# A change to a kernel

A Trainium2 kernel in Tile for eight cores. Each change is traced through the code before it is run; then its result is given, and at the end why.

## The inputs

From the reference program:

~~~python
D_MODEL = 1024
BATCH = 1
SEQ = 1024
DEPTH = 1
CHUNK = 64
N_MIXERS = 2
D_FF = 2816
N_Q_HEADS = 16
N_KV_HEADS = 4
HEAD_DIM = 64
GQA_GROUP = N_Q_HEADS // N_KV_HEADS
Q_DIM = N_Q_HEADS * HEAD_DIM
KV_DIM = N_KV_HEADS * HEAD_DIM
QKV_DIM = Q_DIM + 2 * KV_DIM
WINDOW = 128
WINDOW_CHUNKS = WINDOW // CHUNK
N_PREV_CHUNKS = WINDOW_CHUNKS - 1
KEY_SPAN = WINDOW_CHUNKS * CHUNK
EXPAND = 2
D_INNER = EXPAND * D_MODEL
SSM_HEAD_DIM = 64
SSM_HEADS = D_INNER // SSM_HEAD_DIM
SSM_GROUPS = 8
HEADS_PER_GROUP = SSM_HEADS // SSM_GROUPS
D_STATE = 128
CONV_WIDTH = 4
CONV_DIM = D_INNER + 2 * SSM_GROUPS * D_STATE
IN_PROJ_DIM = D_INNER + CONV_DIM + SSM_HEADS
DT_MIN = 0.001
DT_MAX = 0.1
NORM_EPS = 1e-6
kernel_name = "hybrid_swa_sink_mamba2_macaron"
~~~

The reference program's inputs, by name, type and shape, before any split over the cores:

~~~text
x: bfloat16 [1, 1024, 1024]
ffn1_norm: bfloat16 [1, 1024]
ffn1_w_gate: bfloat16 [1, 1024, 2816]
ffn1_w_up: bfloat16 [1, 1024, 2816]
ffn1_w_down: bfloat16 [1, 2816, 1024]
mix_norm: bfloat16 [1, 1024]
ffn2_norm: bfloat16 [1, 1024]
ffn2_w_gate: bfloat16 [1, 1024, 2816]
ffn2_w_up: bfloat16 [1, 1024, 2816]
ffn2_w_down: bfloat16 [1, 2816, 1024]
attn_w_qkv: bfloat16 [1, 1024, 1536]
attn_b_qkv: bfloat16 [1, 1536]
attn_sinks: bfloat16 [1, 16]
attn_w_o: bfloat16 [1, 1024, 1024]
attn_b_o: bfloat16 [1, 1024]
ssm_w_in: bfloat16 [0, 1024, 6176]
ssm_conv_w: bfloat16 [0, 4, 4096]
ssm_conv_b: bfloat16 [0, 4096]
ssm_dt_bias: bfloat16 [0, 32]
ssm_a_log: bfloat16 [0, 32]
ssm_d: bfloat16 [0, 32]
ssm_norm: bfloat16 [0, 2048]
ssm_w_out: bfloat16 [0, 2048, 1024]
final_norm: bfloat16 [1024]
~~~

## The kernel

This version passes the check below.

~~~python
import numpy as np
import concourse.bass as bass
from concourse import mybir
from concourse.libnrt import (
    PhysicalAddress,
    get_dma_mask_from_physical,
    logical_to_physical_core_id,
)
F32 = mybir.dt.float32
F16 = mybir.dt.float16
BF16 = mybir.dt.bfloat16
ALU = mybir.AluOpType
ACTF = mybir.ActivationFunctionType
AX = mybir.AxisListType
POOL = mybir.EngineType.Pool
ORDERED = {POOL, mybir.EngineType.PE, mybir.EngineType.DVE, mybir.EngineType.Activation}
P = 128
D = 1024
KT = 8
FS = 1408
CH = [256, 384, 384, 384]
CH0 = [0, 256, 640, 1024]
NEG = -1.0e30
ASCALE = 1.0 / 16.0
def input_shard_spec():
    return {
        "ffn1_w_gate": (None, None, "hbm"),
        "ffn1_w_up": (None, None, "hbm"),
        "ffn1_w_down": (None, "hbm", None),
        "ffn2_w_gate": (None, None, "hbm"),
        "ffn2_w_up": (None, None, "hbm"),
        "ffn2_w_down": (None, "hbm", None),
        "attn_w_o": (None, "hbm", None),
        "attn_sinks": (None, "hbm"),
    }
def kernel(tc, ins, outs):
    nc = tc.nc
    out = outs[0]
    mask_np = np.zeros((8, 1), np.float32)
    mask_np[0:2] = NEG
    mask_dram = nc.inline_tensor(mask_np, name="first_chunk_mask")
    ident_dram = nc.inline_tensor(np.eye(P, dtype=np.float16), name="ident16")
    from contextlib import ExitStack
    with ExitStack() as es:
        cst = es.enter_context(tc.sbuf_pool(name="cst", bufs=1))
        wp = es.enter_context(tc.sbuf_pool(name="wp", bufs=1))
        ap = es.enter_context(tc.sbuf_pool(name="ap", bufs=1))
        sp = es.enter_context(tc.sbuf_pool(name="sp", bufs=2))
        sgp = es.enter_context(tc.sbuf_pool(name="sgp", bufs=4))
        acc = es.enter_context(tc.psum_pool(name="acc", bufs=6))
        yps = es.enter_context(tc.psum_pool(name="yps", bufs=1))
        es.enter_context(tc.manual_schedule(engines=ORDERED))
        ident = cst.tile([P, P], F16, name="ident")
        rows1 = cst.tile([8, P], BF16, name="rows1")
        nc.scalar.dma_start(out=rows1[:], in_=ins["ffn1_norm"][0].rearrange("(k p) -> k p", p=P))
        nc.scalar.dma_start(out=ident[:], in_=ident_dram[:])
        nc.scalar.preload_act_table(ACTF.Exp)
        stream = []
        def after(d, other, reason):
            tc.add_manual_dep(
                d.ins, other.ins.name, mybir.DependencyInfo(mybir.DependencyClass.Sync, mybir.DependencyReason.DATA), reason=reason
            )
        def wload(dst, src, depth=3, gate=None):
            d = nc.sync.dma_start(out=dst, in_=src)
            if len(stream) >= depth:
                after(d, stream[-depth], "short weight queue")
            if gate is not None:
                after(d, gate, "the exchange goes first")
            stream.append(d)
        pid_s = nc.sync.partition_id()
        x_sb = [ap.tile([P, D], BF16, name=f"x{b}") for b in range(2)]
        def load_x(b):
            nc.sync.dma_start(out=x_sb[b][:], in_=ins["x"][0][bass.ds((pid_s // 2) * P + b * 512, P), :])
        load_x(0)
        def load_gu(n, c, depth=3):
            wg = wp.tile([P, KT, CH[c]], BF16, name=f"wg_{n}_{c}", tag=f"wg{c}")
            wu = wp.tile([P, KT, CH[c]], BF16, name=f"wu_{n}_{c}", tag=f"wu{c}")
            ks = 4 if c == 0 else 2
            for k in range(0, KT, ks):
                for t, s in ((wg, "gate"), (wu, "up")):
                    src = ins[f"ffn{n}_w_{s}"][0].rearrange("(k p) f -> p k f", p=P)
                    wload(t[:, k : k + ks, :], src[:, k : k + ks, CH0[c] : CH0[c] + CH[c]], depth)
            if n == 1 and c == 0:
                load_x(1)
            return wg, wu
        def load_wd(n, depth=3):
            tiles = [wp.tile([P, 2 if f < 10 else 1, D], BF16, name=f"wd_{n}_{f}", tag=f"wd{f}") for f in range(0, 11, 2)]
            src = ins[f"ffn{n}_w_down"][0].rearrange("(k p) d -> p k d", p=P)
            for sl in H:
                for i, t in enumerate(tiles):
                    wload(t[:, :, sl], src[:, 2 * i : min(2 * i + 2, 11), sl], depth)
            return [tiles[f // 2][:, f % 2, :] for f in range(11)]
        H = [slice(0, 512), slice(512, 1024)]
        gu1 = [load_gu(1, c, 5) for c in range(4)]
        wd1 = load_wd(1, 5)
        hb_s = pid_s % 2
        wqkv = ins["attn_w_qkv"][0].rearrange("(k p) f -> p k f", p=P)
        wk = wp.tile([P, KT, P], BF16, name="wk")
        wv = wp.tile([P, KT, P], BF16, name="wv")
        wq = wp.tile([P, KT, 512], BF16, name="wq")
        wo = wp.tile([P, 4, D], BF16, name="wo")
        boB = cst.tile([P, D], BF16, name="boB")
        fnB = cst.tile([P, D], BF16, name="fnB")
        def load_attn(gate):
            wload(wv[:], wqkv[:, :, bass.ds(hb_s * 128 + 1280, 128)], gate=gate)
            wload(wk[:], wqkv[:, :, bass.ds(hb_s * 128 + 1024, 128)])
            for k in range(0, 8, 2):
                wload(wq[:, k : k + 2, :], wqkv[:, k : k + 2, bass.ds(hb_s * 512, 512)])
            wload(boB[:], ins["attn_b_o"][:, :].to_broadcast([P, D]))
            wosrc = ins["attn_w_o"][0].rearrange("(k p) d -> p k d", p=P)
            for k in range(4):
                wload(wo[:, k, :], wosrc[:, k, :])
        def load_ffn2():
            gu = [load_gu(2, c) for c in range(4)]
            wd = load_wd(2)
            wload(fnB[:], ins["final_norm"][None, :].to_broadcast([P, D]))
            return gu, wd
        ident_b = cst.tile([P, P], BF16, name="ident_b")
        nc.vector.tensor_copy(ident_b[:], ident[:])
        mhalf = cst.tile([P, 1], F32, name="mhalf")
        nc.vector.memset(mhalf[:], -0.5)
        cols = cst.tile([P, 32], F32, name="cols")
        cols1 = cst.tile([P, 8], F32, name="cols1")
        cols_ps = acc.tile([P, 32], BF16, name="cols_ps", tag="acc")
        nc.tensor.transpose(cols_ps[:, 0:8], rows1[:], ident_b[0:8, 0:8])
        nc.vector.tensor_copy(cols1[:], cols_ps[:, 0:8])
        rows = cst.tile([32, P], BF16, name="rows")
        bvB = cst.tile([P, P], BF16, name="bvB")
        sinkB = cst.tile([P, 8], BF16, name="sinkB")
        maskc = cst.tile([64, 1], F32, name="maskc")
        nsink = cst.tile([P, 8], F32, name="nsink")
        sinkf = cst.tile([P, 8], F32, name="sinkf")
        wkd = wp.tile([P, KT, 2, 2, 64], BF16, name="wkd")
        def load_consts():
            pid_g = nc.gpsimd.partition_id()
            hb_g = pid_g % 2
            bq = ins["attn_b_qkv"]
            nc.gpsimd.memset(rows[:], 0.0)
            nc.gpsimd.dma_start(out=rows[8:16, :], in_=ins["mix_norm"][0].rearrange("(k p) -> k p", p=P))
            nc.gpsimd.dma_start(out=rows[16:24, :], in_=ins["ffn2_norm"][0].rearrange("(k p) -> k p", p=P))
            nc.gpsimd.dma_start(out=rows[0:4, :], in_=bq[0][bass.ds(hb_g * 512, 512)].rearrange("(k p) -> k p", p=P))
            nc.gpsimd.dma_start(
                out=rows[4:6, :].rearrange("v (u d) -> v u d", u=2),
                in_=bq[0][bass.ds(hb_g * 128 + 1024, 128)].rearrange("(v d) -> v d", v=2).unsqueeze(1).to_broadcast([2, 2, 64]),
            )
            nc.gpsimd.dma_start(out=bvB[:], in_=bq[:, bass.ds(hb_g * 128 + 1280, 128)].to_broadcast([P, P]))
            nc.gpsimd.dma_start(out=sinkB[:], in_=ins["attn_sinks"][:, :].to_broadcast([P, 8]))
            nc.gpsimd.dma_start(out=maskc[:], in_=mask_dram[bass.ds(pid_g, 1), :].to_broadcast([64, 1]))
        def prep_consts():
            cps = acc.tile([P, 32], BF16, name="cps", tag="acc")
            nc.tensor.transpose(cps[:, 0:24], rows[0:24, :], ident_b[0:24, 0:24])
            nc.vector.tensor_copy(cols[:, 0:24], cps[:, 0:24])
            nc.vector.tensor_scalar(nsink[:], sinkB[:], -1.0, None, op0=ALU.mult)
            nc.vector.tensor_copy(sinkf[:], sinkB[:])
        def prep_wk():
            for dup in range(2):
                nc.vector.tensor_copy(wkd[:, :, :, dup, :], wk[:].rearrange("p k (v d) -> p k v d", v=2))
        def sumsq(x_t, halves=((0, 512), (512, 512))):
            ss = sp.tile([P, 2], F32, name="ss", tag="ss")
            for i, (a, n) in enumerate(halves):
                junk = sp.tile([P, n], F16, name="junk", tag="junk")
                nc.scalar.activation(junk[:], x_t[:, a : a + n], ACTF.Square, scale=1.0 / 32.0, accum_out=ss[:, i : i + 1])
            return ss
        def rstd_of(ss, n):
            r = sp.tile([P, 1], F32, name="rstd", tag="rstd")
            nc.gpsimd.tensor_scalar(ss[:, 0:1], ss[:, 0:1], 1e-6, None, op0=ALU.add)
            if n == 2:
                nc.gpsimd.tensor_tensor(ss[:, 0:1], ss[:, 0:1], ss[:, 1:2], op=ALU.add)
            nc.gpsimd.tensor_tensor(r[:], ss[:, 0:1], mhalf[:], op=ALU.pow)
            return r
        def normalize(x_t, r):
            hn = sp.tile([P, D], F16, name="hn", tag="hn")
            nc.vector.tensor_scalar(hn[:, 0:512], x_t[:, 0:512], r[:], None, op0=ALU.mult)
            nc.scalar.activation(hn[:, 512:1024], x_t[:, 512:1024], ACTF.Copy, scale=r[:])
            return hn
        def to_T(hn, wc, widx, dst):
            for a, n in ((0, 4), (4, 2), (6, 2)):
                tp = acc.tile([P, n, P], F16, name="tp", tag="acc")
                for k in range(n):
                    nc.tensor.transpose(tp[:, k, :], hn[:, (a + k) * P : (a + k + 1) * P], ident[:])
                if a < 6:
                    nc.vector.tensor_tensor(
                        dst[:, a : a + n, :], tp[:], wc[:, widx + a : widx + a + n].unsqueeze(2).to_broadcast([P, n, P]), op=ALU.mult
                    )
                else:
                    for k in range(n):
                        nc.scalar.activation(dst[:, a + k, :], tp[:, k, :], ACTF.Copy, scale=wc[:, widx + a + k : widx + a + k + 1])
        CI = [(c, fi) for c in range(4) for fi in range(CH[c] // P)]
        def gate_up(wgu, f, hT, act):
            c, fi = CI[f]
            gu = acc.tile([P, 2, P], F32, name="gu", tag="acc")
            for j, w in enumerate(wgu[c]):
                for k in range(KT):
                    nc.tensor.matmul(gu[:, j, :], w[:, k, fi * P : (fi + 1) * P], hT[:, k, :], start=(k == 0), stop=(k == KT - 1))
            th = sgp.tile([P, P], F32, name="th", tag="th")
            nc.scalar.activation(th[:], gu[:, 0, :], ACTF.Tanh, scale=0.5)
            vv = sgp.tile([P, P], F32, name="vv", tag="vv")
            nc.vector.scalar_tensor_tensor(vv[:], th[:], 1.0, gu[:, 0, :], op0=ALU.add, op1=ALU.mult)
            nc.vector.scalar_tensor_tensor(act[:, f, :], gu[:, 1, :], 0.5 * ASCALE, vv[:], op0=ALU.mult, op1=ALU.mult)
        def new_y():
            return [yps.tile([P, 512], F32, name=f"y{hf}", tag=f"y{hf}") for hf in range(2)]
        def down(y, hf, act, wd, fs=range(11)):
            for f in fs:
                nc.tensor.matmul(y[hf][:], act[:, f, :], wd[f][:, H[hf]], start=(f == 0), stop=(f == 10))
        class Exchange:
            def __init__(self, key, y, base, mul):
                self.key, self.y, self.base, self.mul = key, y, base, mul
                self.ys = sp.tile([P, D], F16, name="ys", tag="ys")
                self.xr = sp.tile([P, D], F32, name="xr", tag="xr")
                self.xn = ap.tile([P, D], F32, name="xn%d%d" % key, tag="x%d%d" % (key[0] % 2, key[1]))
                self.ss = sp.tile([P, 2], F32, name="ss", tag="ss")
            def evict(self, hf, eng):
                if eng is nc.scalar:
                    return nc.scalar.activation(self.ys[:, H[hf]], self.y[hf][:], ACTF.Copy)
                return nc.vector.tensor_copy(self.ys[:, H[hf]], self.y[hf][:])
            def send(self):
                dst = yrecv[self.key]
                for arm in arms():
                    pa = phys(arm, (arm.logical % 8) ^ 1)
                    for hf in range(2):
                        cc.remote_dma(
                            dst[:, H[hf]],
                            self.ys[:, H[hf]],
                            remote_sem=sem_y[self.key][hf],
                            pid=pa.pnc,
                            routing_id=pa.rid,
                            dma_engine_mask=mask_of(arm, pa),
                        )
            def base_add(self, hf):
                nc.vector.scalar_tensor_tensor(
                    self.xr[:, H[hf]], self.y[hf][:], self.mul, self.base[:, H[hf]], op0=ALU.mult, op1=ALU.add
                )
            def merge(self, hf):
                dst = yrecv[self.key]
                cc.wait_inc(sem_y[self.key][hf], 16, acquire=[dst[:, H[hf]]])
                nc.vector.scalar_tensor_tensor(
                    self.xn[:, H[hf]], dst[:, H[hf]], self.mul, self.xr[:, H[hf]], op0=ALU.mult, op1=ALU.add
                )
                junk = sp.tile([P, 512], F16, name="junk", tag="junk")
                nc.scalar.activation(junk[:], self.xn[:, H[hf]], ACTF.Square, scale=1.0 / 32.0, accum_out=self.ss[:, hf : hf + 1])
            def rstd(self):
                return rstd_of(self.ss, 2)
        MF = 0.5 / ASCALE
        hT1 = [ap.tile([P, KT, P], F16, name=f"hT1_{b}") for b in range(2)]
        act1 = [ap.tile([P, 11, P], F16, name=f"act1_{b}", tag=f"act{b}") for b in range(2)]
        r0 = rstd_of(sumsq(x_sb[0]), 2)
        hn0 = normalize(x_sb[0], r0)
        to_T(hn0, cols1, 0, hT1[0])
        r1 = rstd_of(sumsq(x_sb[1]), 2)
        gate_up(gu1, 0, hT1[0], act1[0])
        hn1 = normalize(x_sb[1], r1)
        gate_up(gu1, 1, hT1[0], act1[0])
        to_T(hn1, cols1, 0, hT1[1])
        load_consts()
        yrecv = {(s, b): ap.tile([P, D], F16, name=f"yr_{s}_{b}") for s in (1, 2, 3) for b in range(2)}
        hx_recv = [ap.tile([P, 3, P], F16, name=f"hx_recv{b}") for b in range(2)]
        hx_send = [ap.tile([P, 3, P], F16, name=f"hx_send{b}") for b in range(2)]
        gath = [ap.tile([P, 3, D], BF16, name=f"gath{b}") for b in range(2)]
        for b in range(2):
            nc.gpsimd.memset(hx_send[b][0:64, 2, :], 0.0)
            nc.gpsimd.memset(gath[b][:], 0.0)
        cc = es.enter_context(
            tc.collective(
                replica_groups=[list(range(8))],
                shared_outs=[t[:] for t in yrecv.values()] + [h[:] for h in hx_recv] + [g[:] for g in gath],
                sems=18,
            )
        )
        sem_y = {k: cc.sems[2 * i : 2 * i + 2] for i, k in enumerate(yrecv)}
        sem_h = cc.sems[12:14]
        sem_g = [[cc.sems[14]] * 3, cc.sems[15:18]]
        def phys(arm, r):
            base = arm.logical - arm.logical % 8
            return PhysicalAddress.from_phys(logical_to_physical_core_id(base + r, arm.node_id_4, trn_type="TRN2"))
        def mask_of(arm, pa):
            return get_dma_mask_from_physical(arm.pa.phys, pa.phys)
        def mask8(arm, pa):
            m = mask_of(arm, pa)
            return sum(1 << i for i in [i for i in range(16) if m >> i & 1][:8])
        def arms():
            return tc.SwitchCoreId([POOL], n=512)
        def halo_send(b):
            for arm in arms():
                rk = arm.logical % 8
                pa = phys(arm, (rk + 2) % 8)
                m = mask8(arm, pa)
                if rk < 6:
                    cc.remote_dma(hx_recv[b][:], hx_send[b][:], remote_sem=sem_h[b], pid=pa.pnc, routing_id=pa.rid, dma_engine_mask=m)
                elif b == 0:
                    for o in range(2):
                        cc.remote_dma(hx_recv[o][:], hx_send[0][:], remote_sem=sem_h[o], pid=pa.pnc, routing_id=pa.rid, dma_engine_mask=m)
        qT = [ap.tile([P, 4, P], F16, name=f"qT{b}") for b in range(2)]
        kT = [ap.tile([P, 2, 192], F16, name=f"kT{b}") for b in range(2)]
        vP = [[ap.tile([P, P], F16, name=f"vP{b}{i}") for i in range(2)] for b in range(2)]
        hT2 = [ap.tile([P, KT, P], F16, name=f"hT2_{b}") for b in range(2)]
        def kv(b):
            h = hT2[b]
            kp = [acc.tile([P, P], F32, name="kp", tag="acc") for v in range(2)]
            vp = acc.tile([P, P], F32, name="vp", tag="acc")
            for k in range(KT):
                nc.tensor.matmul(vp[:], h[:, k, :], wv[:, k, :], start=(k == 0), stop=(k == KT - 1))
            for v in range(2):
                for k in range(KT):
                    nc.tensor.matmul(kp[v][:], wkd[:, k, v], h[:, k, :], start=(k == 0), stop=(k == KT - 1))
            nc.vector.tensor_tensor(hx_send[b][64:128, 2, :], vp[64:128, :], bvB[64:128, :], op=ALU.add)
            nc.scalar.activation(kT[b][:, 0, 64:192], kp[0][:], ACTF.Identity, bias=cols[:, 4:5])
            nc.vector.tensor_scalar(kT[b][:, 1, 64:192], kp[1][:], cols[:, 5:6], None, op0=ALU.add)
            nc.scalar.activation(hx_send[b][:, 0:2, 0:64], kT[b][:, :, 128:192], ACTF.Copy)
            nc.scalar.activation(hx_send[b][:, 0:2, 64:128], kT[b][:, :, 128:192], ACTF.Copy)
            halo_send(b)
            nc.vector.tensor_tensor(vP[b][1][:], vp[:], bvB[:], op=ALU.add)
            nc.vector.tensor_tensor(vP[b][0][64:128, :], vp[0:64, :], bvB[0:64, :], op=ALU.add)
        def q_proj(b):
            h = hT2[b]
            for jp in range(2):
                qp = acc.tile([P, 2, P], F32, name="qp", tag="acc")
                for j in range(2):
                    for k in range(KT):
                        nc.tensor.matmul(
                            qp[:, j, :], wq[:, k, (2 * jp + j) * P : (2 * jp + j + 1) * P], h[:, k, :], start=(k == 0), stop=(k == KT - 1)
                        )
                for j in (2 * jp, 2 * jp + 1):
                    if jp == 0:
                        nc.scalar.activation(qT[b][:, j, :], qp[:, j, :], ACTF.Identity, bias=cols[:, j : j + 1])
                    else:
                        nc.vector.tensor_scalar(qT[b][:, j, :], qp[:, j - 2, :], cols[:, j : j + 1], None, op0=ALU.add)
        def halo_in(b):
            cc.wait_inc(sem_h[b], 8, acquire=[hx_recv[b][:]])
            nc.vector.tensor_copy(kT[b][:, :, 0:64], hx_recv[b][:, 0:2, 0:64])
            nc.vector.tensor_copy(vP[b][0][0:64, :], hx_recv[b][64:128, 2, :])
        def scores(b):
            sc = [acc.tile([P, 4, P], F32, name=f"sc{e}", tag="acc") for e in range(2)]
            for e in range(2):
                rs = slice(e * 64, e * 64 + 64)
                for jj in range(4):
                    for i in range(2):
                        nc.tensor.matmul(
                            sc[e][i * 64 : i * 64 + 64, jj, :],
                            qT[b][rs, jj, i * 64 : i * 64 + 64],
                            kT[b][rs, jj // 2, i * 64 : i * 64 + P],
                            start=True,
                            stop=True,
                        )
            return sc
        def softmax(b, sc):
            pr = sp.tile([P, 2, 4, P], F16, name="pr", tag="pr")
            mx, nm, sm, st, ri = (sp.tile([P, 2, 4], F32, name=n, tag=n) for n in ("mx", "nm", "sm", "st", "ri"))
            sk = [t[:].rearrange("p (j e) -> p e j", e=2) for t in (nsink, sinkf)]
            for e in range(2):
                if b == 0:
                    nc.vector.tensor_scalar(sc[e][0:64, :, 0:64], sc[e][0:64, :, 0:64], maskc[:], None, op0=ALU.add)
                nc.vector.tensor_reduce(mx[:, e, :], sc[e][:], axis=AX.X, op=ALU.max)
                nc.vector.scalar_tensor_tensor(nm[:, e], mx[:, e], -0.125, sk[0][:, e], op0=ALU.mult, op1=ALU.min)
                nc.vector.tensor_tensor(st[:, e], nm[:, e], sk[1][:, e], op=ALU.add)
            for e in range(2):
                nc.scalar.activation(st[:, e], st[:, e], ACTF.Exp)
                for jj in range(4):
                    nc.scalar.activation(
                        pr[:, e, jj, :], sc[e][:, jj, :], ACTF.Exp, bias=nm[:, e, jj : jj + 1], scale=0.125, accum_out=sm[:, e, jj : jj + 1]
                    )
            return pr, sm, st, ri
        def softmax_scale(sfx, e):
            pr, sm, st, ri = sfx
            nc.vector.tensor_tensor(ri[:, e], sm[:, e], st[:, e], op=ALU.add)
            nc.vector.reciprocal(ri[:, e], ri[:, e])
            for jj in range(4):
                nc.vector.tensor_scalar(pr[:, e, jj, :], pr[:, e, jj, :], ri[:, e, jj : jj + 1], None, op0=ALU.mult)
        def p_transpose(pr, pt, e):
            pt_ps = acc.tile([P, 4, P], F16, name="pt_ps", tag="acc")
            for jj in range(4):
                nc.tensor.transpose(pt_ps[:, jj, :], pr[:, e, jj, :], ident[:])
            if e == 0:
                nc.vector.tensor_copy(pt[:, e], pt_ps[:])
            else:
                nc.scalar.activation(pt[:, e], pt_ps[:], ACTF.Copy)
        def pv(b, pt):
            oT = sp.tile([P, 4, P], F16, name="oT", tag="oT")
            for jp in range(2):
                op = acc.tile([P, 2, P], F32, name="op", tag="acc")
                for e in range(2):
                    for j in range(2):
                        for i in range(2):
                            nc.tensor.matmul(
                                op[e * 64 : e * 64 + 64, j, i * 64 : i * 64 + 64],
                                vP[b][i][:, jp * 64 : jp * 64 + 64],
                                pt[:, e, 2 * jp + j, i * 64 : i * 64 + 64],
                                start=True,
                                stop=True,
                            )
                if jp == 0:
                    nc.vector.tensor_copy(oT[:, 0:2], op[:])
                else:
                    nc.scalar.activation(oT[:, 2:4], op[:], ACTF.Copy)
            return oT
        def w_o(y, hf, oT):
            for j in range(4):
                nc.tensor.matmul(y[hf][:], oT[:, j, :], wo[:, j, H[hf]], start=(j == 0), stop=(j == 3))
        def add_bo(x):
            nc.vector.tensor_tensor(x[:], x[:], boB[:], op=ALU.add)
        def final(b, ex, queues):
            xf = sp.tile([P, D], F32, name="xf", tag="xr")
            fo = ap.tile([P, D], BF16, name=f"fo{b}")
            for hf in range(2):
                nc.vector.tensor_tensor(xf[:, H[hf]], ex.xn[:, H[hf]], fnB[:, H[hf]], op=ALU.mult)
            r = ex.rstd()
            nc.vector.tensor_scalar(fo[:, H[0]], xf[:, H[0]], r[:], None, op0=ALU.mult)
            nc.scalar.activation(fo[:, H[1]], xf[:, H[1]], ACTF.Copy, scale=r[:])
            for arm in arms():
                rk = arm.logical % 8
                pa = phys(arm, 0)
                sl = H[rk % 2]
                if rk // 2 > 0:
                    cc.remote_dma(
                        gath[b][:, rk // 2 - 1, sl],
                        fo[:, sl],
                        remote_sem=sem_g[b][rk // 2 - 1],
                        pid=pa.pnc,
                        routing_id=pa.rid,
                        dma_engine_mask=mask8(arm, pa),
                    )
                if rk == 0:
                    if b == 0:
                        cc.wait_inc(sem_g[b][0], 48, acquire=[gath[b][:]])
                    else:
                        for g in range(3):
                            cc.wait_inc(sem_g[b][g], 16, acquire=[gath[b][:, g, :]])
            ov = out[0].rearrange("(b g p) d -> b p g d", b=2, p=P)[b]
            queues[0].dma_start(out=ov[:, 0, :], in_=fo[:])
            if b == 0:
                queues[1].dma_start(out=ov[:, 1:4, :], in_=gath[b][:])
            else:
                for g in range(3):
                    queues[1 + g].dma_start(out=ov[:, 1 + g, :], in_=gath[b][:, g, :])
        def g1(b, *fs):
            for f in fs:
                gate_up(gu1, f, hT1[b], act1[b])
        g1(1, 0, 1)
        g1(0, 2, 3, 4)
        prep_consts()
        g1(1, 2, 3)
        g1(0, 5, 6, 7)
        g1(1, 4)
        g1(0, 8, 9, 10)
        y = new_y()
        ex = Exchange((1, 0), y, x_sb[0], MF)
        down(y, 0, act1[0], wd1, range(0, 6))
        g1(1, 5)
        down(y, 0, act1[0], wd1, range(6, 11))
        ex.evict(0, nc.scalar)
        g1(1, 6)
        down(y, 1, act1[0], wd1, range(0, 6))
        g1(1, 7)
        ex.base_add(0)
        down(y, 1, act1[0], wd1, range(6, 11))
        last = ex.evict(1, nc.vector)
        load_attn(last)
        gu2, wd2 = load_ffn2()
        ex.send()
        ex.base_add(1)
        ex.merge(0)
        g1(1, 8)
        ex.merge(1)
        r = ex.rstd()
        g1(1, 9, 10)
        y = new_y()
        prep_wk()
        hn = normalize(ex.xn, r)
        x1 = [ex.xn, None]
        down(y, 0, act1[1], wd1)
        ex11 = Exchange((1, 1), y, x_sb[1], MF)
        to_T(hn, cols, 8, hT2[0])
        ex11.evict(0, nc.scalar)
        kv(0)
        ex11.base_add(0)
        q_proj(0)
        down(y, 1, act1[1], wd1, range(0, 4))
        halo_in(0)
        sc = scores(0)
        down(y, 1, act1[1], wd1, range(4, 11))
        sfx = softmax(0, sc)
        ex11.evict(1, nc.vector)
        ex11.send()
        pt = sp.tile([P, 2, 4, P], F16, name="pt", tag="pt")
        softmax_scale(sfx, 0)
        p_transpose(sfx[0], pt, 0)
        ex11.base_add(1)
        softmax_scale(sfx, 1)
        p_transpose(sfx[0], pt, 1)
        ex11.merge(0)
        ex11.merge(1)
        oT = pv(0, pt)
        y = new_y()
        add_bo(x1[0])
        ex20 = Exchange((2, 0), y, x1[0], 1.0)
        w_o(y, 0, oT)
        r = ex11.rstd()
        hn = normalize(ex11.xn, r)
        x1[1] = ex11.xn
        ex20.evict(0, nc.scalar)
        w_o(y, 1, oT)
        ex20.evict(1, nc.vector)
        ex20.send()
        to_T(hn, cols, 8, hT2[1])
        ex20.base_add(0)
        ex20.base_add(1)
        kv(1)
        q_proj(1)
        ex20.merge(0)
        ex20.merge(1)
        r = ex20.rstd()
        hn = normalize(ex20.xn, r)
        halo_in(1)
        sc = scores(1)
        hT3 = [ap.tile([P, KT, P], F16, name=f"hT3_{b}", tag=f"hT2_{b}") for b in range(2)]
        act2 = [ap.tile([P, 11, P], F16, name=f"act2_{b}", tag=f"act{b}") for b in range(2)]
        to_T(hn, cols, 16, hT3[0])
        add_bo(x1[1])
        def g2(b, *fs):
            for f in fs:
                gate_up(gu2, f, hT3[b], act2[b])
        g2(0, 0)
        sfx = softmax(1, sc)
        g2(0, 1, 2, 3)
        softmax_scale(sfx, 0)
        g2(0, 4)
        softmax_scale(sfx, 1)
        pt = sp.tile([P, 2, 4, P], F16, name="pt", tag="pt")
        p_transpose(sfx[0], pt, 0)
        p_transpose(sfx[0], pt, 1)
        g2(0, 5)
        oT = pv(1, pt)
        g2(0, 6)
        y = new_y()
        ex21 = Exchange((2, 1), y, x1[1], 1.0)
        w_o(y, 0, oT)
        ex21.evict(0, nc.scalar)
        w_o(y, 1, oT)
        ex21.evict(1, nc.vector)
        ex21.send()
        ex21.base_add(0)
        ex21.base_add(1)
        g2(0, 7, 8, 9, 10)
        ex21.merge(0)
        ex21.merge(1)
        r = ex21.rstd()
        y = new_y()
        ex30 = Exchange((3, 0), y, ex20.xn, MF)
        down(y, 0, act2[0], wd2)
        hn = normalize(ex21.xn, r)
        ex30.evict(0, nc.scalar)
        to_T(hn, cols, 16, hT3[1])
        ex30.base_add(0)
        down(y, 1, act2[0], wd2)
        ex30.evict(1, nc.vector)
        ex30.send()
        ex30.base_add(1)
        g2(1, 0, 1, 2)
        ex30.merge(0)
        ex30.merge(1)
        g2(1, 3, 4)
        final(0, ex30, [nc.sync, nc.sync])
        g2(1, 5, 6, 7, 8, 9, 10)
        y = new_y()
        ex31 = Exchange((3, 1), y, ex21.xn, MF)
        down(y, 0, act2[1], wd2)
        ex31.evict(0, nc.scalar)
        ex31.base_add(0)
        down(y, 1, act2[1], wd2)
        ex31.evict(1, nc.vector)
        ex31.send()
        ex31.base_add(1)
        ex31.merge(0)
        ex31.merge(1)
        final(1, ex31, [nc.scalar, nc.sync, nc.scalar, nc.sync])
~~~

## The check

Each version is built for the chip and then run in the instruction-level simulator with its race detector on. The run must end, and the outputs must be finite and agree with the reference within bounds. A version can fail by a data race, a semaphore race, a deadlock, NaN or inf, wrong values, a read of memory that it has not written, or a refusal by the build. The simulator fills memory that was never written with NaN and refuses most reads of bytes that still belong to an earlier tile. Tile gives a tile its slot at its first write; tiles of one tag take their slots in the order in which the code first writes them, while other ready work may be reordered; a deadlock over slots is found when the kernel is built.

## Change 1, to the kernel above

~~~diff
--- before.py
+++ after.py
@@ -1,3 +1,4 @@
+import ml_dtypes
 import numpy as np
 import concourse.bass as bass
 from concourse import mybir
@@ -36,8 +37,8 @@
 def kernel(tc, ins, outs):
     nc = tc.nc
     out = outs[0]
-    mask_np = np.zeros((8, 1), np.float32)
-    mask_np[0:2] = NEG
+    mask_np = np.zeros((8, P), ml_dtypes.bfloat16)
+    mask_np[0:2, 0:64] = NEG
     mask_dram = nc.inline_tensor(mask_np, name="first_chunk_mask")
     ident_dram = nc.inline_tensor(np.eye(P, dtype=np.float16), name="ident16")
     from contextlib import ExitStack
@@ -101,11 +102,11 @@
         wo = wp.tile([P, 4, D], BF16, name="wo")
         boB = cst.tile([P, D], BF16, name="boB")
         fnB = cst.tile([P, D], BF16, name="fnB")
+        wload(wv[:], wqkv[:, :, bass.ds(hb_s * 128 + 1280, 128)])
+        wload(wk[:], wqkv[:, :, bass.ds(hb_s * 128 + 1024, 128)])
         def load_attn(gate):
-            wload(wv[:], wqkv[:, :, bass.ds(hb_s * 128 + 1280, 128)], gate=gate)
-            wload(wk[:], wqkv[:, :, bass.ds(hb_s * 128 + 1024, 128)])
             for k in range(0, 8, 2):
-                wload(wq[:, k : k + 2, :], wqkv[:, k : k + 2, bass.ds(hb_s * 512, 512)])
+                wload(wq[:, k : k + 2, :], wqkv[:, k : k + 2, bass.ds(hb_s * 512, 512)], gate=gate if k == 0 else None)
             wload(boB[:], ins["attn_b_o"][:, :].to_broadcast([P, D]))
             wosrc = ins["attn_w_o"][0].rearrange("(k p) d -> p k d", p=P)
             for k in range(4):
@@ -115,6 +116,13 @@
             wd = load_wd(2)
             wload(fnB[:], ins["final_norm"][None, :].to_broadcast([P, D]))
             return gu, wd
+        warm_w = cst.tile([P, 512], BF16, name="warm_w")
+        nc.vector.memset(warm_w[:], 0.0)
+        def keep_warm(n):
+            wps = acc.tile([P, 512], F32, name="wps", tag="acc")
+            for i in range(n):
+                nc.tensor.matmul(wps[:], warm_w[:, 0:P], warm_w[:], start=True, stop=True)
+        keep_warm(16)
         ident_b = cst.tile([P, P], BF16, name="ident_b")
         nc.vector.tensor_copy(ident_b[:], ident[:])
         mhalf = cst.tile([P, 1], F32, name="mhalf")
@@ -127,10 +135,10 @@
         rows = cst.tile([32, P], BF16, name="rows")
         bvB = cst.tile([P, P], BF16, name="bvB")
         sinkB = cst.tile([P, 8], BF16, name="sinkB")
-        maskc = cst.tile([64, 1], F32, name="maskc")
+        maskr = cst.tile([1, P], BF16, name="maskr")
+        ones = cst.tile([1, 64], BF16, name="ones")
         nsink = cst.tile([P, 8], F32, name="nsink")
         sinkf = cst.tile([P, 8], F32, name="sinkf")
-        wkd = wp.tile([P, KT, 2, 2, 64], BF16, name="wkd")
         def load_consts():
             pid_g = nc.gpsimd.partition_id()
             hb_g = pid_g % 2
@@ -139,22 +147,17 @@
             nc.gpsimd.dma_start(out=rows[8:16, :], in_=ins["mix_norm"][0].rearrange("(k p) -> k p", p=P))
             nc.gpsimd.dma_start(out=rows[16:24, :], in_=ins["ffn2_norm"][0].rearrange("(k p) -> k p", p=P))
             nc.gpsimd.dma_start(out=rows[0:4, :], in_=bq[0][bass.ds(hb_g * 512, 512)].rearrange("(k p) -> k p", p=P))
-            nc.gpsimd.dma_start(
-                out=rows[4:6, :].rearrange("v (u d) -> v u d", u=2),
-                in_=bq[0][bass.ds(hb_g * 128 + 1024, 128)].rearrange("(v d) -> v d", v=2).unsqueeze(1).to_broadcast([2, 2, 64]),
-            )
+            nc.gpsimd.dma_start(out=rows[4:5, :], in_=bq[:, bass.ds(hb_g * 128 + 1024, 128)])
             nc.gpsimd.dma_start(out=bvB[:], in_=bq[:, bass.ds(hb_g * 128 + 1280, 128)].to_broadcast([P, P]))
             nc.gpsimd.dma_start(out=sinkB[:], in_=ins["attn_sinks"][:, :].to_broadcast([P, 8]))
-            nc.gpsimd.dma_start(out=maskc[:], in_=mask_dram[bass.ds(pid_g, 1), :].to_broadcast([64, 1]))
+            nc.gpsimd.dma_start(out=maskr[:], in_=mask_dram[bass.ds(pid_g, 1), :])
+            nc.gpsimd.memset(ones[:], 1.0)
         def prep_consts():
             cps = acc.tile([P, 32], BF16, name="cps", tag="acc")
             nc.tensor.transpose(cps[:, 0:24], rows[0:24, :], ident_b[0:24, 0:24])
             nc.vector.tensor_copy(cols[:, 0:24], cps[:, 0:24])
             nc.vector.tensor_scalar(nsink[:], sinkB[:], -1.0, None, op0=ALU.mult)
             nc.vector.tensor_copy(sinkf[:], sinkB[:])
-        def prep_wk():
-            for dup in range(2):
-                nc.vector.tensor_copy(wkd[:, :, :, dup, :], wk[:].rearrange("p k (v d) -> p k v d", v=2))
         def sumsq(x_t, halves=((0, 512), (512, 512))):
             ss = sp.tile([P, 2], F32, name="ss", tag="ss")
             for i, (a, n) in enumerate(halves):
@@ -173,12 +176,12 @@
             nc.vector.tensor_scalar(hn[:, 0:512], x_t[:, 0:512], r[:], None, op0=ALU.mult)
             nc.scalar.activation(hn[:, 512:1024], x_t[:, 512:1024], ACTF.Copy, scale=r[:])
             return hn
-        def to_T(hn, wc, widx, dst):
+        def to_T(hn, wc, widx, dst, split=True):
             for a, n in ((0, 4), (4, 2), (6, 2)):
                 tp = acc.tile([P, n, P], F16, name="tp", tag="acc")
                 for k in range(n):
                     nc.tensor.transpose(tp[:, k, :], hn[:, (a + k) * P : (a + k + 1) * P], ident[:])
-                if a < 6:
+                if a < 4 or (a == 4 and split):
                     nc.vector.tensor_tensor(
                         dst[:, a : a + n, :], tp[:], wc[:, widx + a : widx + a + n].unsqueeze(2).to_broadcast([P, n, P]), op=ALU.mult
                     )
@@ -253,11 +256,11 @@
         to_T(hn1, cols1, 0, hT1[1])
         load_consts()
         yrecv = {(s, b): ap.tile([P, D], F16, name=f"yr_{s}_{b}") for s in (1, 2, 3) for b in range(2)}
-        hx_recv = [ap.tile([P, 3, P], F16, name=f"hx_recv{b}") for b in range(2)]
-        hx_send = [ap.tile([P, 3, P], F16, name=f"hx_send{b}") for b in range(2)]
+        hx_recv = [ap.tile([P, 2, P], F16, name=f"hx_recv{b}") for b in range(2)]
+        hx_send = [ap.tile([P, 2, P], F16, name=f"hx_send{b}") for b in range(2)]
         gath = [ap.tile([P, 3, D], BF16, name=f"gath{b}") for b in range(2)]
         for b in range(2):
-            nc.gpsimd.memset(hx_send[b][0:64, 2, :], 0.0)
+            nc.gpsimd.memset(hx_send[b][0:64, 1, :], 0.0)
             nc.gpsimd.memset(gath[b][:], 0.0)
         cc = es.enter_context(
             tc.collective(
@@ -295,22 +298,23 @@
         hT2 = [ap.tile([P, KT, P], F16, name=f"hT2_{b}") for b in range(2)]
         def kv(b):
             h = hT2[b]
-            kp = [acc.tile([P, P], F32, name="kp", tag="acc") for v in range(2)]
+            kp = acc.tile([P, P], F32, name="kp", tag="acc")
             vp = acc.tile([P, P], F32, name="vp", tag="acc")
             for k in range(KT):
                 nc.tensor.matmul(vp[:], h[:, k, :], wv[:, k, :], start=(k == 0), stop=(k == KT - 1))
-            for v in range(2):
-                for k in range(KT):
-                    nc.tensor.matmul(kp[v][:], wkd[:, k, v], h[:, k, :], start=(k == 0), stop=(k == KT - 1))
-            nc.vector.tensor_tensor(hx_send[b][64:128, 2, :], vp[64:128, :], bvB[64:128, :], op=ALU.add)
-            nc.scalar.activation(kT[b][:, 0, 64:192], kp[0][:], ACTF.Identity, bias=cols[:, 4:5])
-            nc.vector.tensor_scalar(kT[b][:, 1, 64:192], kp[1][:], cols[:, 5:6], None, op0=ALU.add)
-            nc.scalar.activation(hx_send[b][:, 0:2, 0:64], kT[b][:, :, 128:192], ACTF.Copy)
-            nc.scalar.activation(hx_send[b][:, 0:2, 64:128], kT[b][:, :, 128:192], ACTF.Copy)
+            for k in range(KT):
+                nc.tensor.matmul(kp[:], wk[:, k, :], h[:, k, :], start=(k == 0), stop=(k == KT - 1))
+            nc.vector.tensor_tensor(hx_send[b][64:128, 1, :], vp[64:128, :], bvB[64:128, :], op=ALU.add)
+            lo, hi = slice(0, 64), slice(64, 128)
+            nc.scalar.activation(kT[b][lo, 0, 64:192], kp[lo, :], ACTF.Identity, bias=cols[lo, 4:5])
+            nc.scalar.activation(kT[b][hi, 1, 64:192], kp[hi, :], ACTF.Identity, bias=cols[hi, 4:5])
+            nc.vector.tensor_copy(kT[b][hi, 0, 64:192], kT[b][lo, 0, 64:192])
+            nc.vector.tensor_copy(kT[b][lo, 1, 64:192], kT[b][hi, 1, 64:192])
+            nc.vector.tensor_copy(hx_send[b][:, 0, :].rearrange("p (v t) -> p v t", v=2), kT[b][:, :, 128:192])
             halo_send(b)
             nc.vector.tensor_tensor(vP[b][1][:], vp[:], bvB[:], op=ALU.add)
             nc.vector.tensor_tensor(vP[b][0][64:128, :], vp[0:64, :], bvB[0:64, :], op=ALU.add)
-        def q_proj(b):
+        def q_proj(b, split=True):
             h = hT2[b]
             for jp in range(2):
                 qp = acc.tile([P, 2, P], F32, name="qp", tag="acc")
@@ -320,14 +324,14 @@
                             qp[:, j, :], wq[:, k, (2 * jp + j) * P : (2 * jp + j + 1) * P], h[:, k, :], start=(k == 0), stop=(k == KT - 1)
                         )
                 for j in (2 * jp, 2 * jp + 1):
-                    if jp == 0:
-                        nc.scalar.activation(qT[b][:, j, :], qp[:, j, :], ACTF.Identity, bias=cols[:, j : j + 1])
+                    if jp == 0 or not split:
+                        nc.scalar.activation(qT[b][:, j, :], qp[:, j - 2 * jp, :], ACTF.Identity, bias=cols[:, j : j + 1])
                     else:
                         nc.vector.tensor_scalar(qT[b][:, j, :], qp[:, j - 2, :], cols[:, j : j + 1], None, op0=ALU.add)
         def halo_in(b):
             cc.wait_inc(sem_h[b], 8, acquire=[hx_recv[b][:]])
-            nc.vector.tensor_copy(kT[b][:, :, 0:64], hx_recv[b][:, 0:2, 0:64])
-            nc.vector.tensor_copy(vP[b][0][0:64, :], hx_recv[b][64:128, 2, :])
+            nc.vector.tensor_copy(kT[b][:, :, 0:64], hx_recv[b][:, 0, :].rearrange("p (v t) -> p v t", v=2))
+            nc.vector.tensor_copy(vP[b][0][0:64, :], hx_recv[b][64:128, 1, :])
         def scores(b):
             sc = [acc.tile([P, 4, P], F32, name=f"sc{e}", tag="acc") for e in range(2)]
             for e in range(2):
@@ -339,28 +343,27 @@
                             qT[b][rs, jj, i * 64 : i * 64 + 64],
                             kT[b][rs, jj // 2, i * 64 : i * 64 + P],
                             start=True,
-                            stop=True,
+                            stop=(b + i > 0),
                         )
+                        if b + i == 0:
+                            nc.tensor.matmul(sc[e][0:64, jj, :], ones[:], maskr[:], start=False, stop=True)
             return sc
-        def softmax(b, sc):
+        def softmax_tiles():
             pr = sp.tile([P, 2, 4, P], F16, name="pr", tag="pr")
-            mx, nm, sm, st, ri = (sp.tile([P, 2, 4], F32, name=n, tag=n) for n in ("mx", "nm", "sm", "st", "ri"))
+            return [pr] + [sp.tile([P, 2, 4], F32, name=n, tag=n) for n in ("mx", "nm", "sm", "st", "ri")]
+        def softmax(sc, sfx, e):
+            pr, mx, nm, sm, st, ri = sfx
             sk = [t[:].rearrange("p (j e) -> p e j", e=2) for t in (nsink, sinkf)]
-            for e in range(2):
-                if b == 0:
-                    nc.vector.tensor_scalar(sc[e][0:64, :, 0:64], sc[e][0:64, :, 0:64], maskc[:], None, op0=ALU.add)
-                nc.vector.tensor_reduce(mx[:, e, :], sc[e][:], axis=AX.X, op=ALU.max)
-                nc.vector.scalar_tensor_tensor(nm[:, e], mx[:, e], -0.125, sk[0][:, e], op0=ALU.mult, op1=ALU.min)
-                nc.vector.tensor_tensor(st[:, e], nm[:, e], sk[1][:, e], op=ALU.add)
-            for e in range(2):
-                nc.scalar.activation(st[:, e], st[:, e], ACTF.Exp)
-                for jj in range(4):
-                    nc.scalar.activation(
-                        pr[:, e, jj, :], sc[e][:, jj, :], ACTF.Exp, bias=nm[:, e, jj : jj + 1], scale=0.125, accum_out=sm[:, e, jj : jj + 1]
-                    )
-            return pr, sm, st, ri
+            nc.vector.tensor_reduce(mx[:, e, :], sc[e][:], axis=AX.X, op=ALU.max)
+            nc.vector.scalar_tensor_tensor(nm[:, e], mx[:, e], -0.125, sk[0][:, e], op0=ALU.mult, op1=ALU.min)
+            nc.vector.tensor_tensor(st[:, e], nm[:, e], sk[1][:, e], op=ALU.add)
+            for jj in range(4):
+                nc.scalar.activation(
+                    pr[:, e, jj, :], sc[e][:, jj, :], ACTF.Exp, bias=nm[:, e, jj : jj + 1], scale=0.125, accum_out=sm[:, e, jj : jj + 1]
+                )
+            nc.scalar.activation(st[:, e], st[:, e], ACTF.Exp)
         def softmax_scale(sfx, e):
-            pr, sm, st, ri = sfx
+            pr, mx, nm, sm, st, ri = sfx
             nc.vector.tensor_tensor(ri[:, e], sm[:, e], st[:, e], op=ALU.add)
             nc.vector.reciprocal(ri[:, e], ri[:, e])
             for jj in range(4):
@@ -369,11 +372,8 @@
             pt_ps = acc.tile([P, 4, P], F16, name="pt_ps", tag="acc")
             for jj in range(4):
                 nc.tensor.transpose(pt_ps[:, jj, :], pr[:, e, jj, :], ident[:])
-            if e == 0:
-                nc.vector.tensor_copy(pt[:, e], pt_ps[:])
-            else:
-                nc.scalar.activation(pt[:, e], pt_ps[:], ACTF.Copy)
-        def pv(b, pt):
+            nc.scalar.activation(pt[:, e], pt_ps[:], ACTF.Copy)
+        def pv(b, pt, between=None):
             oT = sp.tile([P, 4, P], F16, name="oT", tag="oT")
             for jp in range(2):
                 op = acc.tile([P, 2, P], F32, name="op", tag="acc")
@@ -389,6 +389,8 @@
                             )
                 if jp == 0:
                     nc.vector.tensor_copy(oT[:, 0:2], op[:])
+                    if between is not None:
+                        between()
                 else:
                     nc.scalar.activation(oT[:, 2:4], op[:], ACTF.Copy)
             return oT
@@ -434,96 +436,100 @@
         def g1(b, *fs):
             for f in fs:
                 gate_up(gu1, f, hT1[b], act1[b])
-        g1(1, 0, 1)
         g1(0, 2, 3, 4)
         prep_consts()
-        g1(1, 2, 3)
+        g1(1, 0)
         g1(0, 5, 6, 7)
-        g1(1, 4)
+        g1(1, 1)
         g1(0, 8, 9, 10)
         y = new_y()
         ex = Exchange((1, 0), y, x_sb[0], MF)
-        down(y, 0, act1[0], wd1, range(0, 6))
-        g1(1, 5)
-        down(y, 0, act1[0], wd1, range(6, 11))
+        down(y, 0, act1[0], wd1)
         ex.evict(0, nc.scalar)
-        g1(1, 6)
-        down(y, 1, act1[0], wd1, range(0, 6))
-        g1(1, 7)
+        g1(1, 2)
         ex.base_add(0)
-        down(y, 1, act1[0], wd1, range(6, 11))
+        down(y, 1, act1[0], wd1)
         last = ex.evict(1, nc.vector)
         load_attn(last)
         gu2, wd2 = load_ffn2()
         ex.send()
         ex.base_add(1)
+        g1(1, 3)
         ex.merge(0)
-        g1(1, 8)
+        g1(1, 4)
         ex.merge(1)
         r = ex.rstd()
+        g1(1, 5)
+        hn = normalize(ex.xn, r)
+        g1(1, 6)
+        to_T(hn, cols, 8, hT2[0])
+        g1(1, 7)
+        x1 = [ex.xn, None]
+        kv(0)
+        g1(1, 8)
+        q_proj(0)
         g1(1, 9, 10)
-        y = new_y()
-        prep_wk()
-        hn = normalize(ex.xn, r)
-        x1 = [ex.xn, None]
-        down(y, 0, act1[1], wd1)
-        ex11 = Exchange((1, 1), y, x_sb[1], MF)
-        to_T(hn, cols, 8, hT2[0])
-        ex11.evict(0, nc.scalar)
-        kv(0)
-        ex11.base_add(0)
-        q_proj(0)
-        down(y, 1, act1[1], wd1, range(0, 4))
         halo_in(0)
         sc = scores(0)
-        down(y, 1, act1[1], wd1, range(4, 11))
-        sfx = softmax(0, sc)
+        sfx = softmax_tiles()
+        y = new_y()
+        ex11 = Exchange((1, 1), y, x_sb[1], MF)
+        down(y, 0, act1[1], wd1)
+        softmax(sc, sfx, 0)
+        softmax(sc, sfx, 1)
+        ex11.evict(0, nc.scalar)
+        softmax_scale(sfx, 0)
+        down(y, 1, act1[1], wd1)
+        ex11.base_add(0)
+        softmax_scale(sfx, 1)
+        pt = sp.tile([P, 2, 4, P], F16, name="pt", tag="pt")
+        p_transpose(sfx[0], pt, 0)
         ex11.evict(1, nc.vector)
         ex11.send()
-        pt = sp.tile([P, 2, 4, P], F16, name="pt", tag="pt")
-        softmax_scale(sfx, 0)
-        p_transpose(sfx[0], pt, 0)
+        p_transpose(sfx[0], pt, 1)
+        oT = pv(0, pt)
+        add_bo(x1[0])
         ex11.base_add(1)
-        softmax_scale(sfx, 1)
-        p_transpose(sfx[0], pt, 1)
-        ex11.merge(0)
-        ex11.merge(1)
-        oT = pv(0, pt)
         y = new_y()
-        add_bo(x1[0])
         ex20 = Exchange((2, 0), y, x1[0], 1.0)
         w_o(y, 0, oT)
+        ex20.evict(0, nc.scalar)
+        ex11.merge(0)
+        w_o(y, 1, oT)
+        ex20.evict(1, nc.scalar)
+        ex11.merge(1)
         r = ex11.rstd()
+        ex20.send()
+        ex20.base_add(0)
+        ex20.base_add(1)
         hn = normalize(ex11.xn, r)
         x1[1] = ex11.xn
-        ex20.evict(0, nc.scalar)
-        w_o(y, 1, oT)
-        ex20.evict(1, nc.vector)
-        ex20.send()
-        to_T(hn, cols, 8, hT2[1])
-        ex20.base_add(0)
-        ex20.base_add(1)
+        to_T(hn, cols, 8, hT2[1], False)
+        ex20.merge(0)
         kv(1)
-        q_proj(1)
-        ex20.merge(0)
         ex20.merge(1)
         r = ex20.rstd()
+        q_proj(1, False)
         hn = normalize(ex20.xn, r)
-        halo_in(1)
-        sc = scores(1)
         hT3 = [ap.tile([P, KT, P], F16, name=f"hT3_{b}", tag=f"hT2_{b}") for b in range(2)]
         act2 = [ap.tile([P, 11, P], F16, name=f"act2_{b}", tag=f"act{b}") for b in range(2)]
         to_T(hn, cols, 16, hT3[0])
+        halo_in(1)
         add_bo(x1[1])
         def g2(b, *fs):
             for f in fs:
                 gate_up(gu2, f, hT3[b], act2[b])
         g2(0, 0)
-        sfx = softmax(1, sc)
-        g2(0, 1, 2, 3)
+        sc = scores(1)
+        sfx = softmax_tiles()
+        softmax(sc, sfx, 0)
+        g2(0, 1)
+        softmax(sc, sfx, 1)
+        g2(0, 2)
         softmax_scale(sfx, 0)
+        g2(0, 3)
+        softmax_scale(sfx, 1)
         g2(0, 4)
-        softmax_scale(sfx, 1)
         pt = sp.tile([P, 2, 4, P], F16, name="pt", tag="pt")
         p_transpose(sfx[0], pt, 0)
         p_transpose(sfx[0], pt, 1)
@@ -548,9 +554,10 @@
         down(y, 0, act2[0], wd2)
         hn = normalize(ex21.xn, r)
         ex30.evict(0, nc.scalar)
+        ex30.base_add(0)
+        down(y, 1, act2[0], wd2, range(0, 6))
         to_T(hn, cols, 16, hT3[1])
-        ex30.base_add(0)
-        down(y, 1, act2[0], wd2)
+        down(y, 1, act2[0], wd2, range(6, 11))
         ex30.evict(1, nc.vector)
         ex30.send()
         ex30.base_add(1)
~~~

### Trace

1. Hunks in order.
 - `mask_np` becomes an (8, 128) bf16 row with NEG in columns 0..63 of rows 0 and 1.
 - `wv` and `wk` load early; `gate` moves to the first `wq` load.
 - `keep_warm(16)` writes `wps`, tag `acc`.
 - `maskc` and `wkd` go; `maskr` [1,128] and `ones` [1,64] arrive; the key bias becomes one row, `rows[4:5]`.
 - `to_T` and `q_proj` gain `split`.
 - `hx_send`/`hx_recv` shrink from [P,3,P] to [P,2,P].
 - `kv` uses one `kp`, then copies across partition halves.
 - `scores` adds a mask matmul into `sc[e][0:64]`.
 - `softmax` is split by e; `p_transpose` evicts on ScalarE; `pv` gains `between`.
 - The main sequence is reordered around the exchanges, halo, scores and down projections.

2. Early loads. Does an ungated `wload(wv[:], ...)` overwrite a live slot? `wv` and `wk` are untagged single tiles, so their slots are new. `gate=gate if k == 0 else None` changes only when the wq traffic starts. SP still receives wq, boB, wo, then gu2 and wd2. The gu2 chunk 3 slot waits for `g1(1, 9, 10)`. The PE work ahead of that is `q_proj(0)`, which needs `wq`, and wq precedes gu2. No cycle.

3. `keep_warm`. `warm_w` is memset before its 16 reads. `wps` is [128,512] fp32, 2048 bytes, one bank. PSUM is 6 `acc` banks plus y0 and y1, so 8. `wps` is never read; its release depends on the matmuls only, and all of them have start and stop. SBUF gains 1 KiB for `warm_w` plus small rows, and loses `wkd` (8·2·2·64·2 = 4096 bytes). Space closes.

4. Key projection. Does each half of `kT` receive the right head? `wk[:, k, :]` holds 128 columns, so `kp[0:64]` is head 0 and `kp[64:128]` head 1. `rows[4:5, :]` transposed makes `cols[:, 4]` the matching 128 biases; rows 5..7 keep the memset zeros. `kT[lo, 0]` and `kT[hi, 1]` come from `kp`, and the two VectorE copies fill `kT[hi, 0]` and `kT[lo, 1]`. All four quarters of columns 64..191 are written before the halo copy. Each copy has one input, so the two-input quadrant hang does not arise. The Tile dependencies carry ScalarE to VectorE. Closed.

5. Halo. `hx_send[b][:, 0, :]` viewed as (v=2, t=64) takes `kT[:, :, 128:192]`, 2·64 elements against 128. Slot 1 partitions 64..127 take v, partitions 0..63 the memset. Receiver indices match. Each receiver still gets one masked transfer per `sem_h[b]`, and the wait stays at 8. `halo_in(0)` follows `halo_send(0)` on every core, and `halo_in(1)` follows `halo_send(1)`. No cyclic wait.

6. Pool slots after the reorder. `ss` has two slots: `ex.ss`, `ex11.ss`, `ex20.ss` are first written in that order, and `ex20.merge(0)` follows `ex11.rstd()`. `xr` and `ys` likewise rotate after their readers. New y for `ex20` follows `ex11.base_add(1)`. `sc` takes two `acc` slots, leaving four for `gu` in `g2(0, 1)`. `hT3[0]` reuses `hT2_0` after `q_proj(0)`; `hT3[1]` reuses `hT2_1` after `q_proj(1)`. act1[1] receives f = 0..10, each once, before its first down. `add_bo(x1[0])` follows the normalize that reads `ex.xn`. Closed.

7. Softmax and q_proj values. `sfx` unpacks as pr, mx, nm, sm, st, ri in both functions. `st` is formed before its Exp. In `q_proj`, `qp[:, j - 2 * jp, :]` is 0,1 for jp = 0 and 1. `to_T` with split False sends a = 4 to ScalarE with two columns. Closed.

8. Mask values. For b = 0, i = 0 the scores matmul has start=True, stop=False, then `nc.tensor.matmul(sc[e][0:64, jj, :], ones[:], maskr[:], start=False, stop=True)`. By the Trainium skill's PSUM page, start clears bits over the bank in the quadrants written and sets those of its own columns, so the mask adds for that jj. The next jj clears bits again, but earlier columns are complete. i = 1 lies in quadrants 2 and 3. `ones` and `maskr` are written by Pool's memset and DMA before use. -1e30 is finite in bf16. In a serial execution the numbers are right.

9. Which PE rows do these two matmuls use? The scores operands are `qT[b][rs, ...]` with rs = 64..127 when e = 1: K = 64, row tile starting at 64. `ones` and `maskr` sit at partition 0 with K = 1: row tile starting at 0. Both write `sc[1][0:64, jj, :]`, one 2 KiB bank, quadrants 0 and 1. For e = 0 the rows are 0..63 and overlap row 0, so those share the row group.

10. Does anything order the e = 1 pair? They are consecutive on TensorE, and Tile gives two TensorE instructions queue order only. The Trainium skill's TensorE page lets matmuls in different row groups run concurrently, with starts about 4 ns apart, and the PSUM page says different row tiles may not access one bank at the same time, software having to synchronise them; measured writes of this kind into one bank and quadrant raise the collision error. That page also allows wrong sums. The former code gave each e its own `sc[e]` tile, so each bank had one row tile, and the mask was a VectorE op.

11. Trips for e = 1: jj = 0, i = 0 row 64 then mask row 0 into quadrants 0 and 1; i = 1 row 64 into quadrants 2 and 3 directly behind; jj = 1, i = 0 row 64 into quadrants 0 and 1 again; jj = 3 repeats it. Four pairs meet in the same bank with no semaphore between. Could in-order completion close it? In-order start and end do not by themselves stop overlapped streaming, and the PSUM rule names different row tiles in one bank.

12. Weighing: slots, halo, key layout and mask arithmetic close. The open place is the mask matmul from row tile 0 into the bank row tile 64 writes, on every core during `scores(0)`. The forecast is a PSUM bank conflict between two TensorE writes, provided the detector follows row tiles; otherwise the values come out right.

Verdict before the run: it fails with a data race (chance of passing: 35 in 100).

### Result

The version passed the check.

## Why change 1 passed

A near version was refused by the build:

~~~text
AssertionError: matmul: the stationary operand (lhsT) lowers to [[1024, 128], [0, 2], [1, 64]], which must be a [K, M] pattern with exactly one free dimension (got 3 dims including the partition dim); slice or rearrange lhsT so its free dims merge (the compiler back end: "RHS AP can only have one free dimension")
~~~

From that version to this one (the hunks that bear on the fault; 2 others are left out):

~~~diff
--- before.py
+++ after.py
@@ -148,8 +148,5 @@
             nc.gpsimd.dma_start(out=rows[16:24, :], in_=ins["ffn2_norm"][0].rearrange("(k p) -> k p", p=P))
             nc.gpsimd.dma_start(out=rows[0:4, :], in_=bq[0][bass.ds(hb_g * 512, 512)].rearrange("(k p) -> k p", p=P))
-            nc.gpsimd.dma_start(
-                out=rows[4:6, :].rearrange("v (u d) -> v u d", u=2),
-                in_=bq[0][bass.ds(hb_g * 128 + 1024, 128)].rearrange("(v d) -> v d", v=2).unsqueeze(1).to_broadcast([2, 2, 64]),
-            )
+            nc.gpsimd.dma_start(out=rows[4:5, :], in_=bq[:, bass.ds(hb_g * 128 + 1024, 128)])
             nc.gpsimd.dma_start(out=bvB[:], in_=bq[:, bass.ds(hb_g * 128 + 1280, 128)].to_broadcast([P, P]))
             nc.gpsimd.dma_start(out=sinkB[:], in_=ins["attn_sinks"][:, :].to_broadcast([P, 8]))
@@ -302,14 +299,16 @@
         def kv(b):
             h = hT2[b]
-            kp = [acc.tile([P, P], F32, name="kp", tag="acc") for v in range(2)]
+            kp = acc.tile([P, P], F32, name="kp", tag="acc")
             vp = acc.tile([P, P], F32, name="vp", tag="acc")
             for k in range(KT):
                 nc.tensor.matmul(vp[:], h[:, k, :], wv[:, k, :], start=(k == 0), stop=(k == KT - 1))
-            for v in range(2):
-                for k in range(KT):
-                    nc.tensor.matmul(kp[v][:], wk[:, k, v * 64 : v * 64 + 64].unsqueeze(1).to_broadcast([P, 2, 64]), h[:, k, :], start=(k == 0), stop=(k == KT - 1))
+            for k in range(KT):
+                nc.tensor.matmul(kp[:], wk[:, k, :], h[:, k, :], start=(k == 0), stop=(k == KT - 1))
             nc.vector.tensor_tensor(hx_send[b][64:128, 1, :], vp[64:128, :], bvB[64:128, :], op=ALU.add)
-            nc.scalar.activation(kT[b][:, 0, 64:192], kp[0][:], ACTF.Identity, bias=cols[:, 4:5])
-            nc.scalar.activation(kT[b][:, 1, 64:192], kp[1][:], ACTF.Identity, bias=cols[:, 5:6])
+            lo, hi = slice(0, 64), slice(64, 128)
+            nc.scalar.activation(kT[b][lo, 0, 64:192], kp[lo, :], ACTF.Identity, bias=cols[lo, 4:5])
+            nc.scalar.activation(kT[b][hi, 1, 64:192], kp[hi, :], ACTF.Identity, bias=cols[hi, 4:5])
+            nc.vector.tensor_copy(kT[b][hi, 0, 64:192], kT[b][lo, 0, 64:192])
+            nc.vector.tensor_copy(kT[b][lo, 1, 64:192], kT[b][hi, 1, 64:192])
             nc.vector.tensor_copy(hx_send[b][:, 0, :].rearrange("p (v t) -> p v t", v=2), kT[b][:, :, 128:192])
             halo_send(b)
@@ -345,8 +344,8 @@
                             kT[b][rs, jj // 2, i * 64 : i * 64 + P],
                             start=True,
-                            stop=True,
+                            stop=(b + i > 0),
                         )
-                if b == 0:
-                    nc.tensor.matmul(sc[e][0:64, :, 0:64], ones[:], maskr[:].rearrange("p (j k) -> p j k", j=4), start=False, stop=True)
+                        if b + i == 0:
+                            nc.tensor.matmul(sc[e][0:64, jj, :], ones[:], maskr[:], start=False, stop=True)
             return sc
         def softmax_tiles():
~~~

The near version was refused because `wk[:, k, v * 64 : v * 64 + 64].unsqueeze(1).to_broadcast([P, 2, 64])` gave lhsT two free dimensions, `[0, 2], [1, 64]`. The rule comes from the message: a stationary operand is a [K, M] pattern with exactly one free dimension. In this version `wk[:, k, :]` is 128 contiguous columns, one free dimension, so the build accepts it. The duplication across partition halves that the broadcast gave moves to four quarter writes: `kT[b][lo, 0, 64:192]` and `kT[b][hi, 1, 64:192]` from `kp`, then two `nc.vector.tensor_copy` lines fill `hi, 0` and `lo, 1`. `scores` reads both halves, so a missing quarter would have been a read of memory that it has not written. The bias follows: `rows[4:5, :]` is one 128-wide row, used as `cols[lo, 4:5]` and `cols[hi, 4:5]`.

The mask hunk has no part in the refusal, since its stationary operand `ones[:]` is the same in both versions. In this version the mask is sound by values: `stop=(b + i > 0)` leaves the b = 0, i = 0 product open, and `start=False` adds `maskr` on the columns just written. A later `start=True` clears bits, not data, and touches finished columns no more.

The row-tile overlap at e = 1 raised no report here. The skill's PSUM page still names different row tiles in one bank as unsafe; on the chip that was not run.

The trace in hindsight. The forecast in step 12 and the verdict went wrong; the row-tile overlap that steps 9 to 11 find is in the code. The forecast took the PSUM page's row-tile warning to cover this pair (`ones[:]` at partition 0 with K = 1 beside `qT[b][rs, ...]` at 64 with K = 64), and step 12 itself hung the verdict on "provided the detector follows row tiles", which was never settled. The program's order on TensorE and step 8's arithmetic already gave right values. Step 10's "each bank had one row tile" is right for the old `scores`, so the row-tile overlap is new in this change. Step 10's "measured writes of this kind" says too much: the measured collision was between row tiles of one tiling mode, while here one operand has K = 64 and the other K = 1, and the silently wrong sums were seen at 1 to 2 columns per matmul, not at the 128 written here.

Step 4 closed the key layout correctly but did not test that the stationary operand `wk[:, k, :]` has one free dimension, the rule on which the near version's refusal turned. Step 5's "Each receiver still gets one masked transfer per `sem_h[b]`" rests on unchanged send code and holds. Step 11's "Four pairs" counts only e = 1, jj = 0..3, which is right.

To carry over. When a broadcast stationary operand is replaced by a plain slice plus copies, check that lhsT has one free dimension and that every quarter of the destination is written; treat a row-tile overlap of one tiling mode in one PSUM bank and quadrant as a chip risk.
